# A change to a kernel

A Trainium2 kernel in raw Bass. Each change is traced through the code before it is run; then its result is given, and at the end why.

## The inputs

From the reference program:

~~~python
D_MODEL = 1024
BATCH = 1
SEQ = 256
DEPTH = 2
N_EVEN = (DEPTH + 1) // 2
N_ODD = DEPTH // 2
D_FF = 2816
NORM_EPS = 1e-6
ATTN_HEADS = 8
HEAD_DIM = 64
ATTN_WIDTH = ATTN_HEADS * HEAD_DIM
ROT_DIM = HEAD_DIM // 4
ROPE_THETA = 500000.0
MOBA_BLOCK = 256
MOBA_TOPK = 3
MOBA_Q_CHUNK = 32
LRU_WIDTH = 512
LRU_HEADS = 8
LRU_HEAD_DIM = LRU_WIDTH // LRU_HEADS
LRU_CONV = 4
LRU_C = 8.0
AB_IN = 3 * ATTN_WIDTH + 2 * LRU_WIDTH
AB_OUT = ATTN_WIDTH + LRU_WIDTH
SC_WIDTH = D_MODEL
SC_CONV = 3
DEPTH_2 = 1
GRID_W = 64
CTX_LEN = 256
MIX_WIDTH = D_MODEL
FOURIER_HEAD_DIM = 64
FOURIER_WIDTH = MIX_WIDTH // 4
FOURIER_HEADS = FOURIER_WIDTH // FOURIER_HEAD_DIM
SSD_WIDTH = MIX_WIDTH - FOURIER_WIDTH
SSD_HEAD_DIM = 64
SSD_HEADS = SSD_WIDTH // SSD_HEAD_DIM
SSD_GROUPS = 4
SSD_STATE = 128
GROUP_STATE = SSD_GROUPS * SSD_STATE
CONV_WIDTH = 3
CHUNK = 128
N_MOD = 9
MACARON_WEIGHT = 0.5
EPS = 1e-6
CONV_DIM = GROUP_STATE + SSD_WIDTH + GROUP_STATE
_drawn_inputs = setup_inputs
def setup_inputs(seed=0):
    out = dict(first_inputs(seed))
    for name, value in second_inputs(seed + 1).items():
        if name != "x":
            out[name + "_2"] = value
    return out
def setup_inputs(seed=0):
    import zlib
    import numpy as np
    out = dict(_drawn_inputs(seed))
    spreads = {}
    factors = {'lru_gate_a_b': 27.893,
     'lru_gate_x_b': 8.0,
     'ctx_2': 35.912,
     'ada_b_2': 3.429,
     'ffn1_norm_pre_2': 2.83,
     'ffn1_norm_post_2': 3.506,
     'conv_b_2': 8.0,
     'd_skip_2': 30.123,
     'ffn2_norm_pre_2': 3.141,
     'ffn2_norm_post_2': 3.976,
     'c_ctx_2': 4.283}
    for name, (base, spread) in spreads.items():
        noise = np.random.default_rng([zlib.crc32(name.encode()), seed]).standard_normal(out[name].shape)
        drawn = base * np.exp(spread * noise) if base else spread * noise
        out[name] = jnp.asarray(drawn.astype(out[name].dtype))
    for name, factor in factors.items():
        out[name] = (out[name] * factor).astype(out[name].dtype)
    return out
~~~

## The kernel

This version passes the check below. Parts that the changes do not touch are left out, as marked.

~~~python
from contextlib import ExitStack
import numpy as np
import concourse.bass as bass
from concourse import mybir
F32 = mybir.dt.float32
F32R = mybir.dt.float32r
ACT = mybir.ActivationFunctionType
ALU = mybir.AluOpType
AX = mybir.AxisListType
P = 128
D = 1024
KT = D // P
TOK = 256
TT = TOK // P
FF = 2816
FS = 256
STEPS = FF // FS
HEADS, HD = 8, 64
HALF_ROT = HD // 8
LRU_W = 512
LT = LRU_W // P
# ... lines 22 to 24 left out
SSD_H, SSD_P = 12, 64
SSD_W = SSD_H * SSD_P
SSD_G = 4
GW = SSD_W // SSD_G
HPG = SSD_H // SSD_G
FOURIER = 256
XBC_T = (512 + SSD_W + 512) // P
CM_T, XS_T, BM_T = 0, 4, 10
NDT = 2 * SSD_H
# ... lines 34 to 47 left out
BASE, NSLOT = {}, 0
# ... lines 49 to 94 left out
XBC_PAIRS = [[(XS_T + 2 * p, XS_T + 2 * p + 1) for p in range(5)],
             [(XS_T + 2 * p, XS_T + 2 * p + 1) for p in range(3)] + [(CM_T + g, BM_T + g) for g in range(SSD_G)]]
XBC_BANKS = [[4, 5, 0, 1, 2], [0, 1, 2, 3, 0, 7, 0]]
XBC_BEFORE = [0, len(XBC_PAIRS[0])]
ROWS = 32 + SSD_H
MIX_AB, MIX_SC, MIX_SSD = 4, 4, 5
MIX0 = {"ab": 0, "sc": MIX_AB, "ssd": MIX_AB + MIX_SC}
def build(nc, weights, ada_w, x_in, ctx_in, pre_rows, post_rows, small, mod, out):
    with ExitStack() as stack:
        def sb(name, shape, dt=F32):
            return stack.enter_context(nc.sbuf_tensor(name, shape, dt))
        def sem(name):
            return stack.enter_context(nc.semaphore(name))
# ... lines 108 to 112 left out
        actT_hi = sb("actT_hi", [P, 2, TOK], F32R)
        actT_lo = sb("actT_lo", [P, 2, TOK], F32R)
        silu = sb("silu", [P, TT, FS])
        act_tok = sb("act_tok", [P, TT, FS])
        x = sb("x", [P, TT, D])
        xn = sb("xn", [P, TT, D])
# ... lines 119 to 123 left out
        ms = sb("ms", [P, 4])
        rstd = sb("rstd", [P, 4])
        neg_half = sb("neg_half", [P, 8])
        state0 = sb("state0", [P, 2, SSD_G, GW])
        arena = sb("arena", [P, 13580])
        ident = sb("ident", [P, P])
        lru_cols = sb("lru_cols", [P, LT, 8])
# ... lines 131 to 137 stand in the diff
        dt = sb("dt", [P, TT, NDT])
        dta = sb("dta", [P, TT, 2, ROWS])
        neg_a = sb("neg_a", [P, NDT])
        pcol = sb("pcol", [P, TT + 1, NDT])
        exp_p = sb("exp_p", [P, TT, NDT])
        gstat = sb("gstat", [P, 3, TT * SSD_G])
        junk = sb("junk", [P, 2, D // 2])
# ... lines 145 to 147 left out
        def part(at, *shape):
            n = int(np.prod(shape))
            v = arena[:, at:at + n]
            if len(shape) == 2:
                v = v.rearrange("p (a b) -> p a b", a=shape[0])
            elif len(shape) == 3:
                v = v.rearrange("p (a b c) -> p a b c", a=shape[0], b=shape[1])
            return v
# ... lines 156 to 167 left out
        decay = part(6156, LT, TOK)
# ... lines 169 to 180 left out
        cgate = part(0, 2, TOK)
        cx = part(12828, 2, TOK + SC_CONV - 1)
        conv_y = [part(3612, KT // 2, TOK), part(11804, KT // 2, TOK)]
        xbc_of = [part(at, XBC_T, TOK) for at in (3612, 0)]
        bm_tok = part(1536, TT, 512)
# ... lines 186 to 201 stand in the diff
        f_out = junk[:, 0, :].rearrange("p (f l) -> p f l", f=2)
        cb_far = silu
# ... lines 204 to 209 stand in the diff
        landed = [sem(f"landed_{r}") for r in range(RAW)]
        hi_ready, lo_ready, slot_used = sem("hi_ready"), sem("lo_ready"), sem("slot_used")
        consts, late_consts, c_loaded, ctx_loaded, stored = sem("consts"), sem("late_consts"), sem("c_loaded"), sem("ctx_loaded"), sem("stored")
        x_loaded = [sem(f"x_loaded_{t}") for t in range(TT)]
        row_pre, row_post, pre_mod, post_mod = sem("row_pre"), sem("row_post"), sem("pre_mod"), sem("post_mod")
        halves, ssd_consts, dn_scaled, x_scaled = sem("halves"), sem("ssd_consts"), sem("dn_scaled"), sem("x_scaled")
        bias_loaded, row_first = sem("bias_loaded"), sem("row_first")
        ssq_ready, rstd_ready, x_new, xn_ready = sem("ssq_ready"), sem("rstd_ready"), sem("x_new"), sem("xn_ready")
        hT_psum, hT_hi_ready, hT_lo_ready = sem("hT_psum"), sem("hT_hi_ready"), sem("hT_lo_ready")
        first_tok = sem("first_tok")
        silu_ready, act_ready = sem("silu_ready"), sem("act_ready")
        actT_psum, actT_hi_ready, actT_lo_ready = sem("actT_psum"), sem("actT_hi_ready"), sem("actT_lo_ready")
        dve_step, pool_step = sem("dve_step"), sem("pool_step")
        c_ready = sem("c_ready")
        ada_landed = [sem(f"ada_landed_{q}") for q in range(ADA_RING)]
        ada_used, mod_turned, mod_biased, ada_stored = sem("ada_used"), sem("mod_turned"), sem("mod_biased"), sem("ada_stored")
        mixT_psum, mix_hi, mix_lo = sem("mixT_psum"), sem("mix_hi"), sem("mix_lo")
        ab_evac, xc_ready, gates_done, gates_ready = sem("ab_evac"), sem("xc_ready"), sem("gates_done"), sem("gates_ready")
        lam_z, lam_exp, lru_c_ready = sem("lam_z"), sem("lam_exp"), sem("lru_c_ready")
        lru_tanh, lru_decay, lru_ratio, lru_root, rec_ready = sem("lru_tanh"), sem("lru_decay"), sem("lru_ratio"), sem("lru_root"), sem("rec_ready")
        roped, qkT_psum, qkT_hi, qkT_lo = sem("roped"), sem("qkT_psum"), sem("qkT_hi"), sem("qkT_lo")
        scores_done, masked_ready, exp_ready = sem("scores_done"), sem("masked_ready"), sem("exp_ready")
        expT_psum, expT_ready, attn_psum, attn_ready = sem("expT_psum"), sem("expT_ready"), sem("attn_psum"), sem("attn_ready")
        sc_gate, sc_mixed = sem("sc_gate"), sem("sc_mixed")
        dt_wide, dt_turned = sem("dt_wide"), sem("dt_turned")
        dt_z, dt_exp, dta_ready, a_exp = sem("dt_z"), sem("dt_exp"), sem("dta_ready"), sem("a_exp")
        p_psum, p_ready, p_arg, p_exp = sem("p_psum"), sem("p_ready"), sem("p_arg"), sem("p_exp")
        xbc_evac, conv_done, xbc_ready = sem("xbc_evac"), sem("conv_done"), sem("xbc_ready")
# ... lines 238 to 248 stand in the diff
                      "tri": tri, "gate_bd": gate_bd}
        ALL_LATE = 16 * (len(late_tiles) + 1)
        def stream_of(s):
            return ctx_x if s in CTX else x
# ... lines 253 to 275 left out
        def rows_bank(r):
            return (tp, gu)[r % 2][:, :, :]
        def tok_bank(t):
            return (gu, tp)[t][:, :, :].rearrange("p a b -> p (a b)")[:, 0:SSD_W]
        def y_at(t, a, b):
            at = 512 + t * SSD_W
            return x_cols[:, at + a:at + b]
        def by_head(v):
            return v.rearrange("p (h d) -> p h d", d=SSD_P)
# ... lines 285 to 291 left out
        def _(sp):
# ... lines 293 to 308 left out
            for s, name in enumerate(SUB):
                for n in range(BASE[name], LAST[s]):
                    load(n + RAW)
                    at = n - BASE[name] - 4
# ... lines 313 to 326 left out
        def _(pe):
# ... lines 328 to 489 left out
            def ab(s, n0):
# ... lines 491 to 536 left out
                def weighted(h):
                    pe.wait_ge(expT_ready, h + 1)
                    if h == 0:
                        pe.wait_ge(ab_evac, 8)
                    eT, v = expT[h], slice(h * HD, (h + 1) * HD)
                    pe.matmul(dn[:, 1, v], eT[:, 0:P], vtok[:, 0, v], start=True, stop=True)
                    pe.matmul(dn[:, 1, 512 + h * HD:512 + (h + 1) * HD], eT[:, P:2 * P], vtok[:, 0, v],
                              start=True, stop=False)
                    m = pe.matmul(dn[:, 1, 512 + h * HD:512 + (h + 1) * HD], eT[:, 2 * P:3 * P], vtok[:, 1, v],
                                  start=False, stop=True)
                    if h == HEADS - 1:
                        m.then_inc(attn_psum, 1)
# ... lines 549 to 626 left out
            def dt_tokens(turn):
# ... lines 628 to 630 left out
                m.then_inc(dt_turned, 1)
            def log_decays(turn):
                pe.wait_ge(dta_ready, turn + 1)
# ... lines 634 to 655 left out
            def ctx_mix(s, n0):
# ... lines 657 to 666 left out
                pe.wait_ge(conv_done, 2)
                transposed(s + 1, 1)
                log_decays(0)
                pe.wait_ge(conv_done, 5)
# ... lines 671 to 674 left out
                m.then_inc(tokT_psum, 1)
            def context_b_tokens():
                pe.wait_ge(xbc_ready, 5)
                pe.wait_ge(p_ready, 1)
# ... lines 679 to 683 left out
                m.then_inc(tokT_psum, 1)
            def context_states():
                pe.wait_ge(tok_ready, 2 * TT)
                pe.wait_ge(xdt_ready, 2)
# ... lines 688 to 693 left out
            def ssd(s, n0):
                xbc = xbc_of[1]
                def xbc_slot(p, q):
                    col_slot(n0 + 9 + 2 * p + q, xbc_bank(1, p)[:, q * TOK:(q + 1) * TOK])
                def fourier_tokens():
# ... lines 699 to 705 left out
                    m.then_inc(four_psum, 1)
                def fourier_channels():
# ... lines 708 to 712 left out
                    m.then_inc(four_psum, 1)
                def fourier_mixed():
# ... lines 715 to 718 left out
                    m.then_inc(four_psum, 1)
                def differences(r):
                    if r == 0:
                        pe.wait_ge(row_split, 1)
                        pe.wait_ge(p_ready, 2)
# ... lines 724 to 758 stand in the diff
                    m.then_inc(cb_psum, 1)
                def far(g):
                    pe.wait_ge(cb_far_ready, g + 1)
                    if g:
                        pe.wait_ge(yoff_used, TT * g)
                    else:
                        pe.wait_ge(state1_ready, 2)
                        pe.wait_ge(far_ready, 2)
                    c = slice(g * GW, (g + 1) * GW)
                    for t in range(TT):
                        for d in range(2):
# ... lines 770 to 772 left out
                            else:
                                pe.matmul(o, cm, state1[d][:, c], start=True, stop=False)
                                m = pe.matmul(o, cb_far[:, g % 2, d * P:(d + 1) * P], x_far[d][:, c], start=False, stop=True)
                    m.then_inc(yoff_psum, 1)
                def outputs(g):
                    pe.wait_ge(g_ready, g + 1)
                    for j in range(HPG):
# ... lines 780 to 798 stand in the diff
                dt_tokens(1)
                fourier_tokens()
                xbc_slot(0, 1)
                fourier_channels()
                xbc_slot(1, 0)
                log_decays(1)
                fourier_mixed()
                xbc_slot(1, 1)
                differences(0)
                xbc_slot(2, 0)
                differences(1)
# ... lines 810 to 851 stand in the diff
                    pe.wait_ge(y_ready, t + 1)
                    for i in range(SSD_W // P):
                        o = tp[:, t, i * P:(i + 1) * P] if i < 4 else gu[:, t, (i - 4) * P:(i - 3) * P]
                        m = pe.transpose(o, y_sum[:, t, i * P:(i + 1) * P], ident[:])
# ... lines 856 to 866 left out
        def _(act):
            def copy(o, i, done, **kw):
                act.activation(o, i, ACT.Copy, **kw).then_inc(done, 1)
# ... lines 870 to 876 left out
            def after_slots(n, count):
                for q in range(count):
                    upper(n + q + RING)
# ... lines 880 to 944 left out
            def ffn(s, n0):
# ... lines 946 to 953 left out
                def gate(t, bank):
                    act.activation(silu[:, t, :], gu[:, bank, 0:FS], ACT.Silu).then_inc(silu_ready, 1)
# ... lines 956 to 960 left out
                for j in range(2, STEPS - 1):
# ... lines 962 to 967 left out
                    if s == 0 and j == 6:
                        act.wait_ge(lam_z, 1)
                        act.activation(lru_tmp[:, 1, :], lru_tmp[:, 1, :], ACT.Exp).then_inc(lam_exp, 1)
# ... lines 971 to 1005 left out
            def ab(s, n0):
# ... lines 1007 to 1017 left out
                def gates(pair):
                    act.wait_ge(gates_done, pair + 1)
                    for g, o in enumerate((rgate, igate)):
                        for j in range(2):
                            i = 2 * pair + j
                            act.activation(o[:, i, :], lru_bank(g)[:, j, :], ACT.Sigmoid,
                                           bias=lru_cols[:, i, 5 + g:6 + g]).then_inc(gates_ready, 1)
                def exponential(h):
# ... lines 1026 to 1028 left out
                    act.activation(expo[h % 4][:, 0:P], masked[h % 4][:, 0:P], ACT.Exp,
                                   bias=soft[:, 1, h, 0:1], accum_out=soft[:, 2, h, 0:1])
                    act.activation(expo[h % 4][:, P:3 * P], masked[h % 4][:, P:3 * P], ACT.Exp,
                                   bias=soft[:, 1, h, 1:2], accum_out=soft[:, 2, h, 1:2]).then_inc(exp_ready, 1)
# ... lines 1033 to 1063 left out
                for i in range(LT):
                    act.activation(decay[:, i, :], rgate[:, i, :], ACT.Exp, scale=lru_tmp[:, 7, i:i + 1]).then_inc(lru_decay, 1)
# ... lines 1066 to 1121 left out
            def dt_exponential(turn):
                act.wait_ge(dt_z, turn + 1)
                act.activation(dt_tmp[:, 1, :], dt_tmp[:, 1, :], ACT.Exp).then_inc(dt_exp, 1)
            def centre(turn, p, n):
                act.wait_ge(slot_used, n + 2)
                for q, i in enumerate(XBC_PAIRS[turn][p]):
                    m = act.activation(xbc_of[turn][:, i, :], xbc_bank(turn, p)[:, q * TOK:(q + 1) * TOK], ACT.Copy,
                                       scale=ssd_cols[:, i, 1:2])
                m.then_inc(xbc_evac, 1)
            def convolved(turn, p):
                act.wait_ge(conv_done, XBC_BEFORE[turn] + p + 1)
# ... lines 1133 to 1135 left out
            def ctx_mix(s, n0):
                act.activation(neg_a[:], ssd_rows[:, NDT:2 * NDT], ACT.Exp).then_inc(a_exp, 1)
# ... lines 1138 to 1154 left out
                act.wait_ge(tokT_psum, 1)
# ... lines 1156 to 1159 left out
                act.activation(exp_p[:, :, :], exp_p[:, :, :], ACT.Exp).then_inc(p_exp, 1)
            def context_b_tokens():
                act.wait_ge(tokT_psum, 2)
# ... lines 1163 to 1168 left out
            def ssd(s, n0):
                def taken(group, t):
                    if group == 0:
                        act.activation(u_tok[:, t, :], gu[:, 0, 0:FOURIER], ACT.Copy)
                        act.activation(z_tok[:, t, 0:256], gu[:, 0, FOURIER:512], ACT.Silu).then_inc(wide_ready, 1)
                    else:
# ... lines 1175 to 1181 stand in the diff
                        act.wait_ge(yoff_psum, g - 1)
                    copy(cb_far[:, g % 2, :], tp[:, 0, P:3 * P], cb_far_ready)
                xbc0 = n0 + 9
                opening(s, n0, taken, lambda t: None)
                dt_turning(1, n0 + 8)
                after_slots(n0 + 8, 1)
                act.wait_ge(four_psum, 1)
# ... lines 1189 to 1194 stand in the diff
                after_slots(xbc0 + 1, 1)
                act.wait_ge(p_psum, 2)
                copy(logs, log_bank(1), p_ready)
                copy(log_rows, tp[0:ROWS, 1, :], row_split_hi)
# ... lines 1199 to 1228 stand in the diff
                convolved(1, 5)
                after_slots(xbc0 + 10, 2)
                centre(1, 6, xbc0 + 12)
                cb_taken(2)
# ... lines 1233 to 1235 left out
                for t in range(TT):
                    act.wait_ge(y_gated, t + 1)
# ... lines 1238 to 1250 left out
            act.dma_start(ident[:], small["ident"]).then_inc(consts, 16)
# ... lines 1252 to 1262 left out
        def _(dve):
            steps = [0]
            def then(ins):
                steps[0] += 1
                ins.then_inc(dve_step, 1)
                dve.wait_ge(dve_step, steps[0])
            def rest(n):
# ... lines 1270 to 1273 left out
                dve.tensor_tensor(w_lo[:, r, :], raw[:, n % RAW, :], w_hi[:, r, :].bitcast(F32),
                                  ALU.subtract).then_inc(lo_ready, 1)
            def after_slots(n, count):
                for q in range(count):
                    rest(n + q + RING)
            def lower(o, i, hi, done):
                dve.tensor_tensor(o, i, hi.bitcast(F32), ALU.subtract).then_inc(done, 1)
            def out_scaled(s, t):
# ... lines 1282 to 1285 left out
                for half in range(2):
                    c = half_of(half)
                    dve.wait_ge(ssq_ready, 2 * (NORM_N["post", s, t] - 1) + half + 1)
                    dve.tensor_tensor(xn[:, t, c], dn[:, t, c], post_row[:, c], ALU.mult).then_inc(dn_scaled, 1)
            def added(s, t, parts=1):
                dve.wait_ge(dn_scaled, 2 * (X_NEW_N[s] - TT + t + 1))
                dve.wait_ge(rstd_ready, NORM_N["post", s, t])
                for q in range(parts):
                    c = slice(q * D // parts, (q + 1) * D // parts)
                    xt = stream_of(s)[:, t, c]
                    dve.scalar_tensor_tensor(xt, xn[:, t, c], rstd[:, 2 + t:3 + t], xt, ALU.mult, ALU.add).then_inc(x_new, 1)
            def in_scaled(s, t):
# ... lines 1298 to 1300 left out
                dve.tensor_tensor(xn[:, t, :], stream_of(s)[:, t, :], pre_row[:], ALU.mult).then_inc(x_scaled, 1)
            def normalised(s, t):
# ... lines 1303 to 1309 left out
                dve.scalar_tensor_tensor(xn[:, t, :], i, rstd[:, t:t + 1], row[:], ALU.mult,
                                         ALU.add if s in MOD else ALU.mult).then_inc(xn_ready, 1)
# ... lines 1312 to 1363 left out
            def log1p(tiles):
                u, s1, s2, acc = tiles
# ... lines 1366 to 1466 left out
            def ab(s, n0):
# ... lines 1468 to 1507 left out
                def weighted(t):
                    dve.tensor_tensor(attn[:, t, :].rearrange("p (h d) -> p h d", h=HEADS),
                                      dn[:, 1, t * 512:(t + 1) * 512].rearrange("p (h d) -> p h d", h=HEADS),
                                      soft[:, 3, :, t].unsqueeze(2).broadcast_to([P, HEADS, HD]), ALU.mult).then_inc(attn_ready, 1)
                def attn_lower(t):
                    c = (slice(None), slice(0, 4), slice(t * P, (t + 1) * P))
                    dve.wait_ge(mix_hi, 3 + t)
# ... lines 1515 to 1538 left out
                dve.scalar_tensor_tensor(th[:, :, :], rgate[:, :, :], 1.0, th[:, :, :], ALU.add, ALU.mult).then_inc(lru_ratio, 1)
# ... lines 1540 to 1553 left out
                dve.wait_ge(mix_hi, 1)
# ... lines 1555 to 1559 left out
                dve.wait_ge(mix_hi, 2)
# ... lines 1561 to 1568 left out
            def sc(s, n0):
                def mixed_lower(q):
                    hi, lo = mixed_to(q)
                    dve.wait_ge(mix_hi, MIX0["sc"] + q + 1)
# ... lines 1573 to 1601 left out
            def dt_parts():
                z, u, s1, s2, acc, mz = (dt_tmp[:, q, :] for q in range(6))
                return z, u, s1, s2, acc, mz, lambda v: v.rearrange("p (t h) -> p t h", t=TT)
            def dt_biased(turn):
                z, u, s1, s2, acc, mz, both = dt_parts()
                dve.wait_ge(dt_turned, turn + 1)
# ... lines 1608 to 1612 left out
            def dt_softplus(turn):
                z, u, s1, s2, acc, mz, both = dt_parts()
# ... lines 1615 to 1621 left out
                dve.tensor_tensor(dta[:, :, :, 0:SSD_H], by_way, rate, ALU.mult).then_inc(dta_ready, 1)
            def tapped(turn, p):
                dve.wait_ge(xbc_evac, XBC_BEFORE[turn] + p + 1)
                for j, o, v in ((0, slice(1, TOK), slice(0, TOK - 1)), (2, slice(0, TOK - 1), slice(1, TOK))):
                    for q, i in enumerate(XBC_PAIRS[turn][p]):
                        y = xbc_of[turn][:, i, o]
                        src = xbc_bank(turn, p)[:, q * TOK + v.start:q * TOK + v.stop]
                        m = dve.scalar_tensor_tensor(y, src, ssd_cols[:, i, j:j + 1], y, ALU.mult, ALU.add)
                    if j == 0:
                        then(m)
                    else:
                        m.then_inc(conv_done, 1)
            def x_times(w):
                for d in range(2):
# ... lines 1636 to 1638 left out
                    m.then_inc(xdt_ready, 1)
            def ctx_mix(s, n0):
# ... lines 1641 to 1655 left out
                            normalised(SC, t)
                dve.wait_ge(p_ready, 1)
                dve.tensor_tensor(exp_p[:, :, :], pcol[:, 2, :].unsqueeze(1).broadcast_to([P, TT, NDT]),
                                  pcol[:, 0:2, :], ALU.subtract).then_inc(p_arg, 1)
# ... lines 1660 to 1667 stand in the diff
                    c = slice(32, ROWS)
                    dve.wait_ge(row_split_hi, 1)
                    lower(log_rows[c], tp[c, 1, :], log_rows[c], row_split)
                def far_logs():
                    ends = [logs[:, 2 * NDT + d * SSD_H:2 * NDT + (d + 1) * SSD_H] for d in range(2)]
                    own = logs.rearrange("p (a b) -> p a b", a=2)[:, :, 0:SSD_H]
                    dve.wait_ge(p_ready, 2)
                    dve.tensor_scalar(exps[:, 3 * NDT:4 * NDT], logs[:, 2 * NDT:3 * NDT], 1.0, None, ALU.mult)
                    dve.tensor_tensor(exps[:, 2 * NDT:3 * NDT].rearrange("p (d h) -> p d h", d=2),
                                      logs[:, 2 * NDT:3 * NDT].rearrange("p (d h) -> p d h", d=2), own, ALU.subtract)
# ... lines 1678 to 1717 stand in the diff
                after_slots(xbc0 + 2, 2)
# ... lines 1719 to 1737 stand in the diff
                weighted(2)
# ... lines 1739 to 1748 stand in the diff
                        c, r = slice(g * GW, (g + 1) * GW), t * SSD_G + g
                        m = dve.scalar_tensor_tensor(y_sum[:, t, c], y_sum[:, t, c], gstat[:, 2, r:r + 1], ssd_norm[:, c],
                                                     ALU.mult, ALU.mult)
                    m.then_inc(y_ready, 1)
                for t in range(TT):
                    c = slice(t * P, (t + 1) * P)
                    dve.wait_ge(mix_hi, MIX0["ssd"] + 2 + 2 * t)
                    lower(hT_lo[:, 2:6, c], tp[:, t, :].rearrange("p (k c) -> p k c", k=4), hT_hi[:, 2:6, c], mix_lo)
                    dve.wait_ge(mix_hi, MIX0["ssd"] + 3 + 2 * t)
# ... lines 1758 to 1772 left out
        def _(pool):
            steps = [0]
            def then(ins):
                steps[0] += 1
                ins.then_inc(pool_step, 1)
                pool.wait_ge(pool_step, steps[0])
            def inverse_root(kind, s, t):
# ... lines 1780 to 1782 left out
                pool.tensor_scalar(ms[:, c], ssq[:, c, 0], eps, None, ALU.add).then_inc(pool_step, 1)
# ... lines 1784 to 1804 left out
            def rows_in(s):
                rows_load(s)
                rows_scaled(s)
            def later_states():
# ... lines 1809 to 1821 stand in the diff
                    v, _, _, gate = MOD[s]
                    pool.dma_start(by_tile(mod_row), mod_vector(v, gate)).then_inc(row_post, 16)
                    if SUB[s] == "ssd":
                        later_states()
# ... lines 1826 to 1836 left out
            for s, name in enumerate(SUB):
                if s in EARLY and s - 1 in WITH_POST:
                    pool.wait_ge(x_new, X_NEW_N[s - 1])
                pool.wait_ge(xn_ready, TT * (s + 1))
                if s == 0:
                    pool.wait_ge(lo_ready, RING)
                    for v in range(2):
# ... lines 1844 to 1854 stand in the diff
                    for tile_name, tile in late_tiles.items():
                        pool.dma_start(tile if tile_name in ("gate_bd", "causal") else tile[:], small[tile_name]).then_inc(late_consts, 16)
                    pool.dma_start(ssd_rows[:], small["ssd_rows"][0, :].partition_broadcast(P)).then_inc(late_consts, 16)
                    pool.wait_ge(late_consts, ALL_LATE)
                    rows_in(1)
                if s == SOURCE[CTX[0] - 1] + 1:
                    pool.dma_start(ctx_x, ctx_in.rearrange("(t p) d -> p t d", p=P)).then_inc(ctx_loaded, 16)
                    pool.dma_start(ada_bias, small["ada_b"]).then_inc(bias_loaded, 16)
                if name == "ffn_4":
                    pool.wait_ge(slot_used, BASE[name] + 30)
                    for tile_name, tile in (("dft_l", dft_l), ("dft_d", dft_d), ("fourier_bd", fourier_bd)):
                        pool.dma_start(tile, small[tile_name]).then_inc(ssd_consts, 16)
                    pool.dma_start(ssd_norm, small["ssd_norm"][0, :].partition_broadcast(P)).then_inc(ssd_consts, 16)
                if s == FFNS[1]:
                    ada_store(0)
# ... lines 1870 to 1876 stand in the diff
                    if s + 1 in EARLY:
                        pre_roots(s + 1)
                    if s in FFNS[2:4]:
                        ada_store(FFNS.index(s) - 1)
                        pool.wait_ge(ada_stored, 16 * FFNS.index(s))
                if name == "ssd":
                    for t in range(TT):
# ... lines 1884 to 1886 left out
                        pool.tensor_tensor(gstat[:, 2, c], gstat[:, 1, c], neg_half[:, 0:SSD_G], ALU.pow).then_inc(gr_ready, 1)
# ... lines 1888 to 1912 left out
def kernel(x, ffn1_w_gate, ffn1_w_up, ffn1_w_down, ffn2_w_gate, ffn2_w_up, ffn2_w_down, norm_pre,
# ... lines 1914 to 1946 left out
    def pairs(w):
        bd = np.zeros((P, len(w) // 2, P), np.float32)
        for h in range(len(w)):
            at = slice(HD * (h % 2), HD * (h % 2) + HD)
# ... lines 1951 to 1959 left out
    diag = np.where(i[None, :] <= i[:, None], 0.0, -1e30)
# ... lines 1961 to 1963 left out
    small_arrays = {
# ... lines 1965 to 1967 left out
        "rope": np.stack([np.cos(angle), np.sin(angle)], axis=1).reshape(TT, P, 2, HALF_ROT).transpose(1, 0, 2, 3),
        "causal": np.concatenate([diag, np.zeros((P, P)), diag], axis=1),
        "sc_cols": tiles(c_conv_w[0]),
        "ssd_cols": np.concatenate([tiles(conv_w_2[0]), tiles(conv_b_2)], axis=2),
        "tri": np.stack([by_tile(pos[:, None] <= pos[None, :]), by_tile(pos[:, None] >= pos[None, :])], axis=1),
        "dft_l": np.stack([by_tile(np.cos(turn_l) / 16), by_tile(np.sin(turn_l) / 16)], axis=1),
# ... lines 1974 to 1981 stand in the diff
    import concourse.bacc as bacc
    from concourse.bass_utils import run_bass_kernel_spmd
    nc = bacc.Bacc("TRN2", target_bir_lowering=False, num_devices=1)
    arrays = {"weights": stream, "ada_w": ada_w_2[0].T, "x_in": x[0], "ctx_in": ctx_2[0], "pre_rows": pre, "post_rows": post}
    arrays.update(small_arrays)
    arrays = {name: np.ascontiguousarray(v, dtype=np.float32) for name, v in arrays.items()}
# ... lines 1988 to 1995 left out
~~~

## The check

Each version is built for the chip and then run in the instruction-level simulator with its race detector on. The run must end, and the outputs must be finite and agree with the reference within bounds. A version can fail by a data race, a semaphore race, a deadlock, NaN or inf, wrong values, a read of memory that it has not written, or a refusal by the build. The simulator fills memory that was never written with NaN and refuses most reads of bytes that still belong to an earlier tile.

## Change 1, to the kernel above

~~~diff
--- before.py
+++ after.py
@@ -131,7 +131,7 @@
         rope = sb("rope", [P, TT, 2, HALF_ROT])
         sc_cols = sb("sc_cols", [P, KT, SC_CONV])
         ssd_cols = sb("ssd_cols", [P, XBC_T, 4])
-        ssd_rows = sb("ssd_rows", [P, 2 * NDT])
+        ssd_rows = sb("ssd_rows", [P, 2 * NDT + SSD_H])
         tri = sb("tri", [P, 2, TT, TOK])
         mod_cols = sb("mod_cols", [P, ADA_N, 2])
         dt_tmp = sb("dt_tmp", [P, 6, TT * NDT])
@@ -186,16 +186,15 @@
         xs_tok = part(7196, TT, SSD_W)
         x_dt_ctx = [part(8732, TT, SSD_W), part(10268, TT, SSD_W)]
         dt_rows = act_tok[0:NDT, 0, :]
-        select = actT_lo[0:ROWS, 0, 0:2 * SSD_H].rearrange("p (a h) -> p a h", a=2)
+        select = actT_lo[0:ROWS, 0, 0:SSD_H]
         unit, outside = actT_lo[:, 0, P:TOK], actT_lo[:, 1, :].rearrange("p (d c) -> p d c", d=2)
         log_rows = actT_hi[0:ROWS, :, :].rearrange("p d l -> p (d l)")
         decays = part(3584, SSD_H, 2 * TOK)
-        x_dt = [part(9728, TT, SSD_W), part(11264, TT, SSD_W)]
+        x_tok, y_acc = part(9728, TT, SSD_W), part(11264, TT, SSD_W)
         dft_l = part(9728, 2 * TT, TOK).rearrange("p (m t) l -> p m t l", m=2)
         dft_d, fourier_bd = part(10752, 2, P), part(11008, 2, P)
         x_far = [part(1024, SSD_W), part(1792, SSD_W)]
         ssd_norm = part(12800, SSD_W)
-        skip_d = [act_tok[:, q // 2, q % 2 * P:(q % 2 + 1) * P] for q in range(4)] + [xn[:, 0, q * P:(q + 1) * P] for q in range(2)]
         y_sum, y_sq = part(3584, TT, SSD_W), part(5120, TT, SSD_W)
         f_mid = junk[:, :, :].rearrange("p m (f l) -> p m f l", f=2)
         f_T = silu
@@ -204,6 +203,8 @@
         state1 = [v[:, 0:SSD_W] for v in (pre_row, shift_row)]
         y_off = mod_row[:, 0:TT * 2 * GW].rearrange("p (t c) -> p t c", t=TT)
         exps = dt_tmp[:, 0:2, :].rearrange("p a b -> p (a b)")
+        far_rate = dt_tmp[:, 4, 0:NDT]
+        log_dt, shifts = dt_tmp[:, 2, :], dt_tmp[:, 3, :]
         logs = pcol[:, :, :].rearrange("p a b -> p (a b)")
         u_tok = xn[:, :, 0:FOURIER]
         z_tok = xn[:, :, FOURIER:D]
@@ -238,11 +239,11 @@
         tokT_psum, tok_ready, xdt_ready = sem("tokT_psum"), sem("tok_ready"), sem("xdt_ready")
         state_psum, state_ready, wide_ready = sem("state_psum"), sem("state_ready"), sem("wide_ready")
         state1_ready, far_ready, cb_far_ready = sem("state1_ready"), sem("far_ready"), sem("cb_far_ready")
-        skip_added = sem("skip_added")
+        skip_ready, x_taken, shift_ready, y_taken = sem("skip_ready"), sem("x_taken"), sem("shift_ready"), sem("y_taken")
         four_psum, four_ready = sem("four_psum"), sem("four_ready")
         yoff_psum, yoff_used, yoff_added = sem("yoff_psum"), sem("yoff_used"), sem("yoff_added")
         cb_psum = sem("cb_psum")
-        rows_psum, dec_ready, g_ready, skip_loaded = sem("rows_psum"), sem("dec_ready"), sem("g_ready"), sem("skip_loaded")
+        rows_psum, dec_ready, g_ready, dt_log = sem("rows_psum"), sem("dec_ready"), sem("g_ready"), sem("dt_log")
         row_split_hi, row_split, y_gated = sem("row_split_hi"), sem("row_split"), sem("y_gated")
         y_psum, gsq_ready, gr_ready, y_ready = sem("y_psum"), sem("gsq_ready"), sem("gr_ready"), sem("y_ready")
         late_tiles = {"lru_cols": lru_cols, "rope": rope, "causal": causal, "sc_cols": sc_cols, "ssd_cols": ssd_cols,
@@ -724,35 +725,23 @@
                     elif r == 1:
                         pe.wait_ge(four_ready, 3)
                     else:
-                        pe.wait_ge(dec_ready, r - 1)
+                        pe.wait_ge(dec_ready, 2 * (r - 1))
                     for q in range(2):
                         h, bank = 2 * r + q, rows_bank(r)[:, q, :]
-                        pe.matmul(bank, select[:, 0, h:h + 1].broadcast_to([ROWS, P]), log_rows, start=True, stop=False)
-                        minus = select[:, 1, h:h + 1].broadcast_to([ROWS, P])
-                        for at in range(0, 2 * TOK, P):
-                            pe.matmul(bank[:, at:at + P], log_rows[:, at:at + P], minus, start=False, stop=False)
-                        for d in range(2):
-                            m = pe.matmul(bank[:, d * TOK:(d + 1) * TOK], unit, outside[:, d, :].unsqueeze(1).broadcast_to([P, TT, P]),
-                                          start=False, stop=d == 1)
+                        pe.matmul(bank, select[:, h:h + 1].broadcast_to([ROWS, P]), log_rows, start=True, stop=False)
+                        m = pe.matmul(bank.rearrange("p (d t c) -> p d t c", d=2, t=TT), unit,
+                                      outside.unsqueeze(2).broadcast_to([P, 2, TT, P]), start=False, stop=True)
                     m.then_inc(rows_psum, 1)
                 def x_tokens(t):
                     for i in range(SSD_W // P):
                         m = turned_tile(tok_bank(t)[:, i * P:(i + 1) * P], 1, XS_T + i, t)
                     m.then_inc(tokT_psum, 1)
-                def skipped():
-                    pe.wait_ge(conv_done, XBC_BEFORE[1] + 4)
-                    pe.wait_ge(skip_loaded, 16 * 2)
-                    for t in range(TT):
-                        for i in range(SSD_W // P):
-                            m = pe.matmul(y_at(t, i * P, (i + 1) * P), xbc[:, XS_T + i, t * P:(t + 1) * P], skip_d[i],
-                                          start=(t * SSD_W + i * P) % 512 == 0, stop=False)
-                    m.then_inc(skip_added, 1)
                 def correlations(g):
                     pe.wait_ge(xbc_ready, XBC_BEFORE[1] + 4 + g)
                     if g:
                         pe.wait_ge(cb_far_ready, g)
                     else:
-                        pe.wait_ge(xdt_ready, 2 + 4)
+                        pe.wait_ge(x_taken, TT)
                     for st in range(TT):
                         m = pe.matmul(tp[:, 0, st * TOK:(st + 1) * TOK], xbc[:, BM_T + g, st * P:(st + 1) * P],
                                       xbc[:, CM_T + g, :], start=True, stop=True)
@@ -780,19 +769,8 @@
                         h = g * HPG + j
                         c = slice(h * SSD_P, (h + 1) * SSD_P)
                         for t in range(TT):
-                            for d in range(2):
-                                m = pe.matmul(y_at(t, c.start, c.stop), decays[:, h, d * TOK + t * P:d * TOK + (t + 1) * P],
-                                              x_dt[d][:, t, c], start=False, stop=False)
+                            m = pe.matmul(y_at(t, c.start, c.stop), decays[:, h, t * P:(t + 1) * P], x_tok[:, t, c], start=True, stop=True)
                     m.then_inc(y_psum, 1)
-                def far_added(g):
-                    pe.wait_ge(yoff_used, TT * (g + 1))
-                    for t in range(TT):
-                        edges = [g * GW] + [b for b in (512 - t * 256,) if g * GW < b < (g + 1) * GW] + [(g + 1) * GW]
-                        for d in range(2):
-                            for a, b in zip(edges, edges[1:]):
-                                m = pe.matmul(y_at(t, a, b), ident[:], y_off[:, t, d * GW + a - g * GW:d * GW + b - g * GW],
-                                              start=False, stop=d == 1 and (g == SSD_G - 1 or (g, t, b) == (2, 0, 512)))
-                    m.then_inc(yoff_added, 1)
                 opening(s, n0, lambda t: None, lambda group: pe.wait_ge(wide_ready, group + 1))
                 dt_slot(n0 + 8)
                 xbc_slot(0, 0)
@@ -810,42 +788,37 @@
                 differences(2)
                 xbc_slot(2, 1)
                 differences(3)
+                xbc_slot(3, 0)
                 differences(4)
-                xbc_slot(3, 0)
                 differences(5)
                 xbc_slot(3, 1)
-                pe.wait_ge(dec_ready, 6)
+                pe.wait_ge(conv_done, XBC_BEFORE[1] + 1)
+                xbc_slot(4, 0)
+                pe.wait_ge(dec_ready, SSD_H)
                 pe.wait_ge(xbc_ready, XBC_BEFORE[1] + 3)
                 x_tokens(0)
                 x_tokens(1)
-                pe.wait_ge(conv_done, XBC_BEFORE[1] + 1)
-                xbc_slot(4, 0)
-                skipped()
                 xbc_slot(4, 1)
                 correlations(0)
-                pe.wait_ge(xdt_ready, 2 + 4)
+                pe.wait_ge(x_taken, TT)
                 xbc_slot(5, 0)
                 far(0)
                 outputs(0)
                 xbc_slot(5, 1)
                 correlations(1)
-                far_added(0)
                 pe.wait_ge(conv_done, XBC_BEFORE[1] + 5)
                 xbc_slot(6, 0)
                 far(1)
                 outputs(1)
                 xbc_slot(6, 1)
                 correlations(2)
-                far_added(1)
                 far(2)
                 outputs(2)
                 correlations(3)
-                far_added(2)
                 far(3)
                 outputs(3)
-                far_added(3)
                 pe.wait_ge(mix_lo, MIX0["ssd"] + 1)
-                pe.wait_ge(y_gated, 2)
+                pe.wait_ge(y_taken, 2)
                 for k in range(2):
                     down_slot(n0 + 23 + k, tokens_of(actT_hi, actT_lo, range(TT)), k, start=k == 0)
                 def y_turned(t):
@@ -1175,7 +1148,17 @@
                         act.activation(z_tok[:, t, 256:SSD_W], gu[:, 1, :], ACT.Silu).then_inc(wide_ready, 1)
                 def decay(r):
                     act.wait_ge(rows_psum, r + 1)
-                    act.activation(decays[:, 2 * r:2 * r + 2, :], rows_bank(r), ACT.Exp).then_inc(dec_ready, 1)
+                    for q in range(2):
+                        h = 2 * r + q
+                        for t in range(TT):
+                            for d in range(2):
+                                at = slice(d * TOK + t * P, d * TOK + (t + 1) * P)
+                                m = act.activation(decays[:, h, at], rows_bank(r)[:, q, at], ACT.Exp,
+                                                   bias=shifts[:, t * NDT + d * SSD_H + h:t * NDT + d * SSD_H + h + 1])
+                        m.then_inc(dec_ready, 1)
+                def x_taken_from(t):
+                    act.wait_ge(tokT_psum, 2 + t + 1)
+                    copy(x_tok[:, t, :], tok_bank(t), x_taken)
                 def cb_taken(g):
                     act.wait_ge(g_ready, g + 1)
                     if g >= 2:
@@ -1189,6 +1172,8 @@
                 copy(f_mid[:, :, :, :], gu[:, :, :].rearrange("p m (f c) -> p m f c", f=2), four_ready)
                 dt_exponential(1)
                 centre(1, 0, xbc0)
+                act.wait_ge(dt_log, 1)
+                act.activation(log_dt, log_dt, ACT.Ln).then_inc(dt_log, 1)
                 after_slots(xbc0, 1)
                 act.wait_ge(four_psum, 2)
                 copy(f_T[:, :, :], gu[:, 0, :].rearrange("p (f c) -> p f c", f=2), four_ready)
@@ -1199,30 +1184,32 @@
                 act.wait_ge(four_psum, 3)
                 copy(f_out, gu[:, 1, :].rearrange("p (f c) -> p f c", f=2), four_ready)
                 centre(1, 1, xbc0 + 2)
+                act.wait_ge(shift_ready, 1)
+                decay(0)
                 act.wait_ge(p_arg, 2)
                 act.activation(exps[:, 2 * NDT:4 * NDT], exps[:, 2 * NDT:4 * NDT], ACT.Exp).then_inc(p_exp, 1)
                 act.activation(exps[:, 0:2 * NDT], exps[:, 0:2 * NDT], ACT.Exp).then_inc(p_exp, 1)
                 after_slots(xbc0 + 2, 1)
-                decay(0)
-                after_slots(xbc0 + 3, 1)
                 decay(1)
                 decay(2)
                 centre(1, 2, xbc0 + 4)
+                after_slots(xbc0 + 3, 1)
                 decay(3)
+                after_slots(xbc0 + 4, 1)
                 decay(4)
-                after_slots(xbc0 + 4, 1)
                 decay(5)
+                centre(1, 3, xbc0 + 6)
                 for p in range(3):
                     convolved(1, p)
-                centre(1, 3, xbc0 + 6)
-                act.wait_ge(rows_psum, 6)
-                copy(actT_hi[:, :, :], f_out, mix_hi)
                 after_slots(xbc0 + 5, 1)
                 convolved(1, 3)
+                for t in range(TT):
+                    x_taken_from(t)
                 after_slots(xbc0 + 6, 2)
                 centre(1, 4, xbc0 + 8)
                 cb_taken(0)
                 convolved(1, 4)
+                copy(actT_hi[:, :, :], f_out, mix_hi)
                 after_slots(xbc0 + 8, 2)
                 centre(1, 5, xbc0 + 10)
                 cb_taken(1)
@@ -1660,8 +1647,7 @@
             def ssd(s, n0):
                 def selected():
                     a, b = ident[0:ROWS, 0:SSD_H], ident[0:ROWS, 32:ROWS]
-                    dve.tensor_tensor(select[:, 0, :], a, b, ALU.add)
-                    dve.scalar_tensor_tensor(select[:, 1, :], a, -1.0, b, ALU.mult, ALU.subtract)
+                    dve.tensor_tensor(select, a, b, ALU.add)
                     dve.tensor_scalar(unit, ident[:], 1.0, None, ALU.mult)
                     dve.tensor_scalar(outside, tri[:, :, 0, 0:P], -1.0, 1.0e30, ALU.add, ALU.mult)
                 def rows_lower():
@@ -1678,40 +1664,45 @@
                     dve.tensor_scalar(exps[:, 0:3 * NDT].rearrange("p (a b) -> p a b", a=2)[:, :, 0:SSD_H], own, 1.0, None, ALU.mult)
                     dve.tensor_tensor(exps[:, SSD_H:NDT], logs[:, SSD_H:NDT], ends[1], ALU.subtract)
                     dve.tensor_tensor(exps[:, NDT:NDT + SSD_H], logs[:, NDT:NDT + SSD_H], ends[0], ALU.subtract).then_inc(p_arg, 1)
-                def x_scaled_by_dt(t):
-                    dve.wait_ge(tokT_psum, 2 + t + 1)
-                    for d in range(2):
-                        w = dt[:, t, d * SSD_H:(d + 1) * SSD_H].unsqueeze(2).broadcast_to([P, SSD_H, SSD_P])
-                        dve.tensor_tensor(by_head(x_dt[d][:, t, :]), by_head(tok_bank(t)), w, ALU.mult).then_inc(xdt_ready, 1)
                 def weighted(g):
                     heads = slice(g * HPG, (g + 1) * HPG)
                     dve.wait_ge(cb_psum, g + 1)
-                    dve.wait_ge(dec_ready, (g * HPG + HPG - 1) // 2 + 1)
+                    dve.wait_ge(dec_ready, (g + 1) * HPG)
                     near = tp[:, 0, :].rearrange("p (b c) -> p b c", c=P)[:, 0:4:3, :].unsqueeze(1).broadcast_to([P, HPG, TT, P])
-                    for d in range(2):
-                        w = decays[:, heads, d * TOK:(d + 1) * TOK].rearrange("p h (b c) -> p h b c", c=P)
-                        m = dve.tensor_tensor(w, w, near, ALU.mult)
-                    m.then_inc(g_ready, 1)
+                    ways = [decays[:, heads, d * TOK:(d + 1) * TOK].rearrange("p h (b c) -> p h b c", c=P) for d in range(2)]
+                    then(dve.tensor_tensor(ways[0], ways[0], ways[1], ALU.add))
+                    dve.tensor_tensor(ways[0], ways[0], near, ALU.mult).then_inc(g_ready, 1)
                 def far_scaled(g):
                     dve.wait_ge(yoff_psum, g + 1)
                     if g:
-                        dve.wait_ge(yoff_added, g)
+                        dve.wait_ge(yoff_added, 2 * g)
                     else:
                         dve.wait_ge(p_exp, 3)
                         dve.wait_ge(post_mod, POST_MOD_N[s])
+                        dve.wait_ge(skip_ready, 2)
                     for t in range(TT):
                         w = exps[:, t * NDT:(t + 1) * NDT].rearrange("p (d h) -> p d h", d=2)[:, :, g * HPG:(g + 1) * HPG]
                         bank, o = (v.rearrange("p (d h c) -> p d h c", d=2, h=HPG) for v in (gu[:, t, 0:2 * GW], y_off[:, t, :]))
                         dve.tensor_tensor(o, bank, w.unsqueeze(3).broadcast_to([P, 2, HPG, SSD_P]), ALU.mult).then_inc(yoff_used, 1)
+                    dve.wait_ge(yoff_used, TT * (g + 1))
+                    acc = y_acc[:, :, g * GW:(g + 1) * GW]
+                    for d in range(2):
+                        dve.tensor_tensor(acc, acc, y_off[:, :, d * GW:(d + 1) * GW], ALU.add).then_inc(yoff_added, 1)
+                        dve.wait_ge(yoff_added, 2 * g + d + 1)
                 xbc0 = n0 + 9
                 opening(s, n0, lambda group, t: None, lambda t: None, lambda q: None)
                 dt_biased(1)
                 selected()
                 after_slots(n0 + 8, 1)
                 dt_softplus(1)
+                dve.wait_ge(dta_ready, 2)
+                dve.tensor_scalar(log_dt, dt[:, :, :].rearrange("p t h -> p (t h)"), 1.0e-37, None, ALU.max).then_inc(dt_log, 1)
                 tapped(1, 0)
                 after_slots(xbc0, 1)
                 rows_lower()
+                dve.wait_ge(p_ready, 2)
+                dve.wait_ge(dt_log, 2)
+                dve.tensor_tensor(shifts, log_dt, logs[:, 0:2 * NDT], ALU.subtract).then_inc(shift_ready, 1)
                 far_logs()
                 after_slots(xbc0 + 1, 1)
                 tapped(1, 1)
@@ -1719,19 +1710,18 @@
                 tapped(1, 2)
                 after_slots(xbc0 + 4, 1)
                 tapped(1, 3)
+                after_slots(xbc0 + 5, 1)
+                tapped(1, 4)
+                after_slots(xbc0 + 6, 1)
+                weighted(0)
+                after_slots(xbc0 + 7, 1)
                 dve.wait_ge(mix_hi, MIX0["ssd"] + 1)
                 lower(actT_lo[:, :, :], f_out, actT_hi[:, :, :], mix_lo)
-                x_scaled_by_dt(0)
-                x_scaled_by_dt(1)
-                after_slots(xbc0 + 5, 2)
-                tapped(1, 4)
-                weighted(0)
-                after_slots(xbc0 + 7, 1)
                 far_scaled(0)
                 after_slots(xbc0 + 8, 1)
                 tapped(1, 5)
+                after_slots(xbc0 + 9, 1)
                 weighted(1)
-                after_slots(xbc0 + 9, 1)
                 far_scaled(1)
                 after_slots(xbc0 + 10, 1)
                 tapped(1, 6)
@@ -1739,10 +1729,13 @@
                 far_scaled(2)
                 weighted(3)
                 far_scaled(3)
+                dve.wait_ge(y_psum, SSD_G)
+                for t in range(TT):
+                    dve.tensor_tensor(y_sum[:, t, :], y_at(t, 0, SSD_W), y_acc[:, t, :], ALU.add).then_inc(y_taken, 1)
+                for t in range(TT):
+                    dve.wait_ge(y_taken, t + 1)
+                    dve.tensor_tensor(y_sum[:, t, :], y_sum[:, t, :], z_tok[:, t, :], ALU.mult).then_inc(y_gated, 1)
                 after_slots(xbc0 + 11, 3)
-                dve.wait_ge(yoff_added, SSD_G)
-                for t in range(TT):
-                    dve.tensor_tensor(y_sum[:, t, :], y_at(t, 0, SSD_W), z_tok[:, t, :], ALU.mult).then_inc(y_gated, 1)
                 for t in range(TT):
                     dve.wait_ge(gr_ready, t + 1)
                     for g in range(SSD_G):
@@ -1809,13 +1802,18 @@
                 pool.wait_ge(p_exp, 2)
                 for d in range(2):
                     w = exps[:, 3 * NDT + d * SSD_H:3 * NDT + (d + 1) * SSD_H].unsqueeze(2).broadcast_to([P, SSD_H, SSD_P])
+                    if d == 0:
+                        then(pool.tensor_tensor(far_rate.rearrange("p (d h) -> p d h", d=2), exps[:, 2 * NDT:3 * NDT].rearrange("p (d h) -> p d h", d=2),
+                                                dt[:, :, :].rearrange("p t h -> p (t h)").rearrange("p (a b) -> p a b", b=SSD_H)[:, 0:4:3, :], ALU.mult))
                     pool.tensor_tensor(by_head(state1[d]), by_head(state0[:, d, :, :].rearrange("p g c -> p (g c)")), w, ALU.mult).then_inc(state1_ready, 1)
             def far_inputs():
                 for d in range(2):
-                    pool.wait_ge(xdt_ready, 2 + (1 if d == 0 else 4))
-                    pool.wait_ge(skip_added, 1)
-                    w = exps[:, 2 * NDT + d * SSD_H:2 * NDT + (d + 1) * SSD_H].unsqueeze(2).broadcast_to([P, SSD_H, SSD_P])
-                    pool.tensor_tensor(by_head(x_far[d]), by_head(x_dt[d][:, d, :]), w, ALU.mult).then_inc(far_ready, 1)
+                    pool.wait_ge(x_taken, d + 1)
+                    w = far_rate[:, d * SSD_H:(d + 1) * SSD_H].unsqueeze(2).broadcast_to([P, SSD_H, SSD_P])
+                    pool.tensor_tensor(by_head(x_far[d]), by_head(x_tok[:, d, :]), w, ALU.mult).then_inc(far_ready, 1)
+                for t in range(TT):
+                    w = ssd_rows[:, 2 * NDT:].unsqueeze(2).broadcast_to([P, SSD_H, SSD_P])
+                    pool.tensor_tensor(by_head(y_acc[:, t, :]), by_head(x_tok[:, t, :]), w, ALU.mult).then_inc(skip_ready, 1)
             def rows_out(s):
                 pool.dma_start(post_row[:], post_rows[s, :].partition_broadcast(P)).then_inc(row_post, 16)
                 if s in MOD:
@@ -1844,11 +1842,6 @@
                         pool.dma_start(c_row[:, v, :], small["c_rows"][v, :].partition_broadcast(P)).then_inc(c_loaded, 16)
                 if s in OPENED:
                     pool.wait_ge(slot_used, BASE[name] + 14)
-                if name == "ssd":
-                    pool.wait_ge(four_psum, 1)
-                    pool.wait_ge(dt_turned, 2)
-                    pool.dma_start(act_tok[:, :, :].rearrange("p a b -> p (a b)"), small["skip_d"][:, 0:4 * P]).then_inc(skip_loaded, 16)
-                    pool.dma_start(xn[:, 0, 0:2 * P], small["skip_d"][:, 4 * P:]).then_inc(skip_loaded, 16)
                 if s in WITH_POST:
                     rows_out(s)
                 if s == 0:
@@ -1870,7 +1863,7 @@
                     pool.wait_ge(ada_stored, 16)
                 if name == "ssd":
                     far_inputs()
-                    pool.wait_ge(yoff_added, SSD_G)
+                    pool.wait_ge(yoff_added, 2 * SSD_G)
                     rows_load(s + 1)
                 elif 0 < s < len(SUB) - 1:
                     rows_in(s + 1)
@@ -1974,8 +1967,7 @@
         "dft_d": np.stack([np.kron(np.eye(2), np.cos(turn_d) / 8), np.kron(np.eye(2), -np.sin(turn_d) / 8)], axis=1),
         "fourier_bd": pairs(fourier_w_2[0]),
         "c_rows": np.concatenate([c_2, c_ctx_2[None, :]]),
-        "ssd_rows": np.concatenate([dt_bias_2.reshape(1, NDT), a_log_2.reshape(1, NDT)], axis=1),
-        "skip_d": np.stack([np.diag(v) for v in np.repeat(d_skip_2.reshape(SSD_H), SSD_P).reshape(-1, P)], axis=1).reshape(P, SSD_W),
+        "ssd_rows": np.concatenate([dt_bias_2.reshape(1, NDT), a_log_2.reshape(1, NDT), d_skip_2.reshape(1, SSD_H)], axis=1),
         "ssd_norm": ssd_norm_2,
         "ada_b": np.repeat(ada_b_2[0].reshape(3, ADA_GROUP, 1, P), 2, axis=2).reshape(3, 2 * ADA_GROUP, P).transpose(1, 0, 2),
     }
~~~

### Trace

1. Hunks in the diff's order.
 - `ssd_rows` gains 12 floats.
 - Views: `select` loses its minus half. `x_dt` becomes `x_tok` (arena 9728–11264) and `y_acc` (11264–12800). `skip_d` goes. `far_rate`, `log_dt` and `shifts` alias `dt_tmp` slots 4, 2 and 3.
 - Semaphores: `skip_added` and `skip_loaded` go. `skip_ready`, `x_taken`, `shift_ready`, `y_taken` and `dt_log` come.
 - PE: `differences` drops the minus matmuls, `skipped` and `far_added` go, `outputs` does one matmul per block with `start=True`, and the slot order changes.
 - ACT: `decay` becomes four biased Exps per head, `x_taken_from` and an Ln are added, and the `f_out` copy moves.
 - DVE: `log_dt`, `shifts`, the two-way sum in `weighted`, the adds into `y_acc`, and `y_taken`.
 - Pool: `far_rate`, `far_inputs` on `x_tok`, the skip product, and removal of the `skip_d` DMAs.
 - Host: `d_skip_2` is appended to `ssd_rows`.

2. Algebra of the decay. The old bank held L(l) − L(s) + mask, and x was multiplied by dt per way. The new bank holds L(l) + mask, with bias `shifts[:, t*NDT + d*SSD_H + h]` = log dt − L(s). For h=0, t=1, d=1 the index is 36. In `logs` (three groups of 24) that is t=1, d=1, h=0, and in flattened `dt` the same. The last index is 24+12+11 = 47, inside 48. Masked entries are about −1e30 and give 0. The `max` at 1e-37 keeps Ln finite, at about −85. Both ways then share `x_tok`, so their sum times `near` is right.

3. `dt_tmp` slots. Is slot 2 still in use when `log_dt` is written? `dve.wait_ge(dta_ready, 2)` follows the last softplus operation, which closes it. `dt_log` goes 0→1 on DVE, ACT waits for 1 and raises it to 2, and DVE waits for 2. `logs` is at `p_ready` 2. `shifts` raises `shift_ready`, and ACT waits on that before `decay(0)`. `far_rate` (slot 4) is written after `p_exp` 2, which needs `p_arg` 2, a DVE increment later than the softplus. Closed.

4. `far_rate` picks `[:, 0:4:3, :]` of four groups of 12: group 0 (t0, d0) and group 3 (t1, d1). That matches `x_tok[:, d, :]`. The `then` orders the write before the later Pool reads. The Pool's step counter also depends on the left-out lines of `inverse_root`.

5. Operand forms. `bank` as [P,2,2,128] against `outside` broadcast to [P,2,2,128] is 512 columns, one bank, with three free dims. ACT reads PSUM and writes SBUF with a [P,1] bias. Pool's new products use SBUF only. `weighted` has at most one PSUM input. All legal.

6. `dec_ready` is now two per `decay`, 12 in all. `differences(2)` waits for 2 (pair 0 read from `tp`), `differences(5)` waits for 8 (pairs 0–3), and `x_tokens` waits for 12. `weighted(g)` waits for 3(g+1), which covers heads up to 3g+2. Closed.

7. PSUM banks. `x_tokens(0)` fills `gu` and `x_tokens(1)` fills `tp`. `correlations(0)` and `xbc_slot(5, 0)` wait for `x_taken` 2, and `far(0)` follows them. `y_at` covers columns 512–2047 of `x_cols`. `outputs(0)` waits for `g_ready` 1, after the DVE taps 1–3, and `correlations(0)` already needs `xbc_ready` 9. `start=True` clears bits but not data, as the Trainium skill says in its PSUM page, and no output here accumulates, so neighbouring blocks in a bank survive. The final `down_slot` waits for `y_taken` 2. Closed.

8. Arena. `x_tok` replaces `dft_l`, `dft_d` and `fourier_bd` (9728–11264). ACT has waited for `four_psum` 3 by then. `y_acc` ends at 12800, where `ssd_norm` starts. `y_sum` (3584–5120) lies in `decays` and is written after `y_psum` 4. Closed.

9. `x_far` is `part(1024, 768)` and `part(1792, 768)`. `xbc_of[1]` is `part(0, 14, 256)`, so XS tile 4+i starts at 1024+256i. `x_far[0]` therefore covers XS tiles 4, 5 and 6, and `x_far[1]` covers tiles 7, 8 and 9. Who still reads those tiles when Pool writes them? The removed reader `skipped()` took `xbc[:, XS_T + i, ...]`, and its wait `pool.wait_ge(skip_added, 1)` went with it. Another reader remains: `x_tokens(t)` transposes `turned_tile(..., 1, XS_T + i, t)` for both t.

10. Values for that reader. `x_tokens(0)` raises `tokT_psum` to 3 and `x_tokens(1)` raises it to 4. ACT's `x_taken_from(0)` waits for `tokT_psum` 3, copies, and makes `x_taken` 1. Pool with d=0 waits only for `x_taken` 1 and then writes `x_far[0]`, arena 1024–1792. `x_tokens(1)` reads columns 128–255 of tiles 4–6: 1152–1280, 1408–1536 and 1664–1792. Nothing in the chain PE(`tokT_psum` 3) → ACT → Pool includes `x_tokens(1)`.

11. Could another wait order them? Before `far_inputs`, Pool's printed waits in this sub-layer are `xn_ready`, `slot_used` and, in `later_states`, `p_exp` 2. `p_exp` 2 comes from ACT near `decay(0)`, well before the transposes. The `four_psum` and `dt_turned` waits are gone and were early too. The old `skip_added` came after `x_tokens(1)` in PE order, and PE matmuls complete in program order, so it covered both reads. The new d=0 pass has no such cover. For d=1, `x_taken` 2 needs `tokT_psum` 4, so `x_far[1]` is safe.

12. In time, six transposes may well end before a 768-column ACT copy does, so values could come out right. The accesses remain unordered, and the race detector judges that. The body of `turned_tile` is left out, but its arguments name turn 1 and tile XS_T+i, and it must read the convolved tiles.

13. Remaining order. `f_out` goes to `actT_hi` after `decay(5)` has waited for `rows_psum` 6, so `log_rows` is free. `lower` waits for `mix_hi`. `far_scaled(0)` waits for `skip_ready` 2, which needs only `x_taken` 2. `yoff_added` reaches 8, matching Pool's `2 * SSD_G`. For g=0, PE goes `correlations` → DVE `g_ready` 1 → ACT `cb_far_ready` → `far(0)` → DVE, with no cycle. The slots each engine awaits come earlier in PE order.

14. Weighing. The arithmetic, banks and counts hold. The one fault is Pool's write of `x_far[0]` after `x_taken` 1, against PE's `x_tokens(1)` read of the same XS tiles. It is unordered on every schedule. A data race is forecast, with wrong values only a possible consequence.

Verdict before the run: it fails with a data race (chance of passing: 13 in 100).

### Result

The version failed with a data race.

~~~text
RaceCondition: Single-core race (core 0)
WRITE(arena) without proper synchronization with prior op READ(arena) which is PE instruction #7124, but this WRITE is only synchronized with PE instructions through #7121.
Prior Instruction I-9411 :  PE Matmult out=[dt.float32@tp_set+256:[[1024, 128], [1, 128]]] in=[dt.float32@ident_set:[[128, 128], [1, 128]], dt.float32@arena_set+1664:[[13580, 128], [1, 128]]] start_tensor_calc=True stop_tensor_calc=True is_transpose=True tile_size=(128, 128) tile_position=(0, 0) 
Current Instruction I-16638 :  PL TensorTensor wait:S[x_taken]>=1 out=[dt.float32@arena_set+1024:[[13580, 128], [1, 768]]] in=[dt.float32@arena_set+9728:[[13580, 128], [1, 768]], dt.float32@dt_tmp_set+192:[[288, 128], [1, 12], [0, 64]]] op=AluOpType.mult  update:S[far_ready]++1
~~~

## Trying a fix

Steps 9 to 11 found this fault: the Pool write at arena 1024, released by `x_taken` 1, is unordered against the PE transpose reading arena 1664, tile 6 in `x_tokens(1)`. The first pass needs `x_taken` at `TT`, which follows `tokT_psum` 4.

~~~diff
--- before.py
+++ after.py
@@ -1809,5 +1809,5 @@
             def far_inputs():
                 for d in range(2):
-                    pool.wait_ge(x_taken, d + 1)
+                    pool.wait_ge(x_taken, TT)
                     w = far_rate[:, d * SSD_H:(d + 1) * SSD_H].unsqueeze(2).broadcast_to([P, SSD_H, SSD_P])
                     pool.tensor_tensor(by_head(x_far[d]), by_head(x_tok[:, d, :]), w, ALU.mult).then_inc(far_ready, 1)
~~~

ACT makes the second `x_taken` increment only after `tokT_psum` 4, so both Pool passes now follow every transpose of tiles 4 to 9. Neither ACT copy waits for `far_ready` or `skip_ready`, so the later wait closes no cycle, and no count or space changes. The remaining risk is a later fault in the reordered slots, the aliased views or the values, which this early stop may have hidden. Chance of passing: 77 in 100.

The patched version passed the check.

The run confirms that with `x_taken` at `TT` the race is gone and that no later fault shows in the simulator; the patched version was not run on a chip. The patch cures the fault. It gives up the overlap of the first `x_far` product with ACT's second copy, which is slightly more order than the transposes alone need. The skip products already followed both copies, so no further place needs mending.

## Why change 1 failed

The rule that decides the case comes from the code: a write into overlaid bytes must be ordered after every read of the old contents, so a count that covers only the first of two readers is not enough by itself.

Before the change, `pool.wait_ge(skip_added, 1)` protected the overlay: `skipped` followed both `x_tokens` in PE order, and the Trainium skill's page on TensorE says that matmuls complete in program order.

The Trainium skill's architecture overview calls unsynchronised access by engines to the same memory a real hazard, so a chip is exposed too.

The trace in hindsight. Steps 9 to 11 decided it. Steps 9 and 10 hold, and so does the conclusion of step 11, but its list of Pool's printed waits leaves out the wait on `pool_step` in `then`, which counts only Pool's own instructions and orders no PE read. Recounted, step 2's 47, step 6's 12, step 7's `xbc_ready` 9, step 13's 8 and the arena bounds hold. Step 13's "needs only `x_taken` 2" is too narrow: Pool raises `skip_ready` in program order after `later_states`, so it also needs `p_exp` 2, which closes no cycle.

Steps 4 and 12 leaned on left-out bodies (`inverse_root`, `turned_tile`). The message settles the second, since the transpose reads the arena. The patched version keeps every other part of the change, so the closings on banks, `dt_tmp` slots, `dec_ready` and `yoff_added` are supported in the simulator, and the d=1 pass was already safe. Whether a chip would show wrong values remains open.

To carry over. When a change deletes a block together with a wait on its semaphore, list every earlier read or write which the wait also ordered, on whichever engine, and check that the waits that remain still order each of them before a new write to the same bytes. At `d = 0` a loop wait of `d + 1` orders only the first producer, even if the overlay also holds tiles that later producers read.
